# Moving the low-part subtractions of the weight operands from GpSimd to the Vector engine for the stick-breaking steps

A Trainium2 kernel in raw Bass, reviewed for correctness before it was run.

## The reference

~~~python
import math
import jax, jax.numpy as jnp
from jax import lax
import numpy as np
D_MODEL = 1024
BATCH = 1
SEQ = 1024
DEPTH = 1
CHUNK = 64
HEAD_DIM = 64
SWA_Q_HEADS = 8
SWA_KV_HEADS = 2
SWA_GROUP = SWA_Q_HEADS // SWA_KV_HEADS
SWA_WIDTH = SWA_Q_HEADS * HEAD_DIM
SWA_KV_WIDTH = SWA_KV_HEADS * HEAD_DIM
SWA_WINDOW = 128
SWA_WINDOW_CHUNKS = SWA_WINDOW // CHUNK
SB_HEADS = 8
SB_WIDTH = SB_HEADS * HEAD_DIM
SB_BLOCK = 128
ROPE_THETA = 10000.0
LN_EPS = 1e-5
DEEPNORM_ALPHA = (2.0 * DEPTH) ** 0.25
DEEPNORM_BETA = (8.0 * DEPTH) ** -0.25
COL_SIZES = (SWA_WIDTH, SWA_KV_WIDTH, SWA_KV_WIDTH, SWA_WIDTH,
             SB_WIDTH, SB_WIDTH, SB_WIDTH, SB_WIDTH,
             D_MODEL, D_MODEL)
IN_WIDTH = sum(COL_SIZES)
kernel_name = "hybrid_swa_sink_stickbreaking_gated_deepnorm"
def rope(x, positions):
    half = HEAD_DIM // 2
    inv_freq = ROPE_THETA ** (-jnp.arange(half, dtype=jnp.float32) / half)
    ang = positions.astype(jnp.float32)[:, None] * inv_freq[None, :]
    cos = jnp.cos(ang)[None, :, None, :]
    sin = jnp.sin(ang)[None, :, None, :]
    x1 = x[..., :half].astype(jnp.float32)
    x2 = x[..., half:].astype(jnp.float32)
    out = jnp.concatenate([x1 * cos - x2 * sin, x2 * cos + x1 * sin], axis=-1)
    return out.astype(x.dtype)
def swa_sink_attention(q, k, v, sinks):
    B, S = q.shape[0], q.shape[1]
    nc = S // CHUNK
    W = SWA_WINDOW_CHUNKS
    qc = q.reshape(B, nc, CHUNK, SWA_KV_HEADS, SWA_GROUP, HEAD_DIM)
    def band(t):
        tc = t.reshape(B, nc, CHUNK, SWA_KV_HEADS, HEAD_DIM)
        tp = jnp.pad(tc, ((0, 0), (W - 1, 0), (0, 0), (0, 0), (0, 0)))
        return jnp.concatenate([tp[:, i:i + nc] for i in range(W)], axis=2)
    kb, vb = band(k), band(v)
    scores = jnp.einsum('bcqhgd,bckhd->bchgqk', qc, kb).astype(jnp.float32) * (HEAD_DIM ** -0.5)
    chunk_idx = jnp.arange(nc)[:, None]
    key_chunk_off = (jnp.arange(W * CHUNK) // CHUNK)[None, :]
    key_valid = (chunk_idx - (W - 1) + key_chunk_off) >= 0
    scores = jnp.where(key_valid[None, :, None, None, None, :], scores, -jnp.inf)
    sink = jnp.broadcast_to(
        sinks.astype(jnp.float32).reshape(SWA_KV_HEADS, SWA_GROUP)[None, None, :, :, None, None],
        scores.shape[:-1] + (1,))
    probs = jax.nn.softmax(jnp.concatenate([scores, sink], axis=-1), axis=-1)[..., :-1]
    out = jnp.einsum('bchgqk,bckhd->bcqhgd', probs.astype(v.dtype), vb)
    return out.reshape(B, S, SWA_WIDTH)
def stick_breaking_attention(q, k, v):
    B, S, H, D = q.shape
    nb = S // SB_BLOCK
    kpos = jnp.arange(S)
    qb = q.reshape(B, nb, SB_BLOCK, H, D).transpose(1, 0, 3, 2, 4)
    def one_block(args):
        q_blk, blk = args
        qpos = blk * SB_BLOCK + jnp.arange(SB_BLOCK)
        z = jnp.einsum('bhtd,bshd->bhts', q_blk, k).astype(jnp.float32) * (D ** -0.5)
        causal = kpos[None, :] < qpos[:, None]
        log_keep = jnp.where(causal, -jax.nn.softplus(z), 0.0)
        between = lax.cumsum(log_keep, axis=3, reverse=True) - log_keep
        w = jnp.where(causal, jnp.exp(jax.nn.log_sigmoid(z) + between), 0.0)
        return jnp.einsum('bhts,bshd->bhtd', w.astype(v.dtype), v)
    out = lax.map(one_block, (qb, jnp.arange(nb)))
    return out.transpose(1, 0, 3, 2, 4).reshape(B, S, H * D)
def layer_norm(x, g, b):
    xf = x.astype(jnp.float32)
    mu = jnp.mean(xf, axis=-1, keepdims=True)
    var = jnp.mean(jnp.square(xf - mu), axis=-1, keepdims=True)
    y = (xf - mu) * lax.rsqrt(var + LN_EPS) * g.astype(jnp.float32) + b.astype(jnp.float32)
    return y.astype(x.dtype)
def hybrid_layer(x, w_in, b_in, sinks, w_up_a, w_up_b, w_out, ln_g, ln_b):
    B, S, _ = x.shape
    h = jnp.einsum('bsd,de->bse', x, w_in) + b_in
    split_points = [int(p) for p in np.cumsum(COL_SIZES)[:-1]]
    q_a, k_a, v_a, gate_a, q_b, k_b, v_b, gate_b, mg_a, mg_b = jnp.split(h, split_points, axis=-1)
    positions = jnp.arange(S)
    q_a = rope(q_a.reshape(B, S, SWA_Q_HEADS, HEAD_DIM), positions)
    k_a = rope(k_a.reshape(B, S, SWA_KV_HEADS, HEAD_DIM), positions)
    v_a = v_a.reshape(B, S, SWA_KV_HEADS, HEAD_DIM)
    o_a = swa_sink_attention(q_a, k_a, v_a, sinks) * jax.nn.silu(gate_a)
    y_a = jnp.einsum('bse,ed->bsd', o_a, w_up_a)
    o_b = stick_breaking_attention(q_b.reshape(B, S, SB_HEADS, HEAD_DIM),
                                   k_b.reshape(B, S, SB_HEADS, HEAD_DIM),
                                   v_b.reshape(B, S, SB_HEADS, HEAD_DIM))
    o_b = o_b * jax.nn.silu(gate_b)
    y_b = jnp.einsum('bse,ed->bsd', o_b, w_up_b)
    merged = jax.nn.sigmoid(mg_a) * y_a + jax.nn.sigmoid(mg_b) * y_b
    sub = jnp.einsum('bsd,de->bse', merged, w_out)
    return layer_norm(DEEPNORM_ALPHA * x + sub, ln_g, ln_b)
def setup_inputs(seed: int = 0) -> dict:
    key = jax.random.key(seed)
    ks = jax.random.split(key, 9)
    f32 = jnp.float32
    x = jax.random.normal(ks[0], (BATCH, SEQ, D_MODEL), f32)
    w_in = jax.random.normal(ks[1], (DEPTH, D_MODEL, IN_WIDTH), f32) * D_MODEL ** -0.5
    b_in = 0.02 * jax.random.normal(ks[2], (DEPTH, IN_WIDTH), f32)
    sinks = 0.5 * jax.random.normal(ks[3], (DEPTH, SWA_Q_HEADS), f32)
    w_up_a = jax.random.normal(ks[4], (DEPTH, SWA_WIDTH, D_MODEL), f32) * (SWA_WIDTH ** -0.5) * DEEPNORM_BETA
    w_up_b = jax.random.normal(ks[5], (DEPTH, SB_WIDTH, D_MODEL), f32) * (SB_WIDTH ** -0.5) * DEEPNORM_BETA
    w_out = jax.random.normal(ks[6], (DEPTH, D_MODEL, D_MODEL), f32) * (D_MODEL ** -0.5) * DEEPNORM_BETA
    ln_g = 1.0 + 0.02 * jax.random.normal(ks[7], (DEPTH, D_MODEL), f32)
    ln_b = 0.02 * jax.random.normal(ks[8], (DEPTH, D_MODEL), f32)
    return {"x": x, "w_in": w_in, "b_in": b_in, "sinks": sinks, "w_up_a": w_up_a,
            "w_up_b": w_up_b, "w_out": w_out, "ln_g": ln_g, "ln_b": ln_b}
def reference(x, w_in, b_in, sinks, w_up_a, w_up_b, w_out, ln_g, ln_b):
    for l in range(DEPTH):
        x = hybrid_layer(x, w_in[l], b_in[l], sinks[l], w_up_a[l], w_up_b[l],
                         w_out[l], ln_g[l], ln_b[l])
    return x
_drawn_inputs = setup_inputs
def setup_inputs(seed=0):
    import zlib
    import numpy as np
    out = dict(_drawn_inputs(seed))
    spreads = {}
    factors = {'b_in': 8.0, 'sinks': 8.0, 'w_up_a': 4.056, 'ln_g': 2.862, 'ln_b': 2.991}
    for name, (base, spread) in spreads.items():
        noise = np.random.default_rng([zlib.crc32(name.encode()), seed]).standard_normal(out[name].shape)
        drawn = base * np.exp(spread * noise) if base else spread * noise
        out[name] = __import__('jax').numpy.asarray(drawn.astype(out[name].dtype))
    for name, factor in factors.items():
        out[name] = (out[name] * factor).astype(out[name].dtype)
    return out
~~~

## The kernel before

This version passed the check below.

Parts that the change does not touch are left out, as marked.

~~~python
from contextlib import ExitStack
import numpy as np
import concourse.bass as bass
from concourse import mybir
F32 = mybir.dt.float32
F32R = mybir.dt.float32r
ACT = mybir.ActivationFunctionType
ALU = mybir.AluOpType
AX_X = mybir.AxisListType.X
P = 128
SEQ = 1024
D = 1024
HD = 64
KT = D // P
SB = SEQ // P
HALF = 512
CHUNK = 64
NCHUNK = SEQ // CHUNK
GROUP = 4
PAIRS = 4
SCALE = HD ** -0.5
ALPHA = 2.0 ** 0.25
LN_EPS = 1e-5
K_A, V_A = 0, 1
PAIR_TILES = 2
N_PAIRS = 20
UP_0 = PAIR_TILES + 2 * N_PAIRS
W_OUT = UP_0 + KT
N_TILES = W_OUT + KT
Q_PAIRS, G_PAIRS, MG_PAIR = (0, 1), (2, 3), 12
WARM_UP = 24
BETWEEN = 16
STEPS = 4 * PAIRS
ORDER = (1, 2, 6, 3, 7, 5, 4)
NP = len(ORDER)
OPERAND = {1: 0, 2: 1, 3: 2, 4: 3, 5: 4, 6: 5, 7: 6}
N_PRODUCTS = NP * N_PAIRS
WINDOW_0, WINDOW_1 = 14, 18
STEP_0 = 42
LAST_PAIR = NP * (N_PAIRS - 1)
UP_BANKS = ((2, 3, 4, 5), (6, 7, 0, 1))
BLOCKS = ((0, 0), (0, 1), (1, 1), (1, 0))
GATE_SLOT = {(0, 0): 0, (0, 1): 2, (1, 1): 4, (1, 0): 1}
# ... lines 44 to 70 left out
def slots(s):
    at = 2 * STEP_0 + NP * s
    return (at, at + 1), (at + 2,), (at + 3, at + 4), (at + 5,), (at + 6,)
def completed(s, slot):
    return [i // 2 for i in slots(s)[slot] if i % 2]
def next_parts(q):
    return {0: (q + 3, q + 4), 5: (), 6: (q + 3,)}.get(q % NP, (q + 4,)) if q < N_PRODUCTS - 4 else ()
def ring_order():
# ... lines 79 to 90 left out
RING = ring_order()
RING_AT = {key: i for i, key in enumerate(RING)}
def ring_count(i, outputs):
    return sum((kind == "o") == outputs for kind, _, _ in RING[:i])
def out_bank(s, h):
    return ((2, 3), (4, 5), (6, 7), (0, 1))[s % 4][h]
def mma3(pe, out, w_hi, w_lo, x_hi, x_lo, first, last, goes_on=False):
    pe.matmul(out, w_hi, x_hi, start=first, stop=False, skip_group_check=goes_on)
    pe.matmul(out, w_hi, x_lo, start=False, stop=False, skip_group_check=goes_on)
    return pe.matmul(out, w_lo, x_hi, start=False, stop=last, skip_group_check=goes_on)
def build(nc, xt, xn, w, bias, cos, sin, sinks, ln_g, ln_b, out):
    with ExitStack() as ctx:
        def sb(name, shape, dt=F32, where=ctx):
            return where.enter_context(nc.sbuf_tensor(name, shape, dt))
        def sem(name):
            return ctx.enter_context(nc.semaphore(name))
# ... lines 107 to 112 left out
        t_ops = sb("t_ops", [P, 3, 2, 4, HALF], F32R)
        w_hi = sb("w_hi", [P, 2, D], F32R)
        w_lo = sb("w_lo", [P, 2, D], F32R)
        raw = sb("raw", [P, 2, D])
        w_x = sb("w_x", [P, HALF])
# ... lines 118 to 169 left out
        sig_d = nc.dram_tensor("sig_d", (KT, 2, P, SEQ), F32, kind="Internal").ap()
        gate_d = nc.dram_tensor("gate_d", (GROUP, P, SEQ), F32, kind="Internal").ap()
        o_d = nc.dram_tensor("o_d", (KT, P, SEQ), F32, kind="Internal").ap()
        ps = ctx.enter_context(nc.psum_tensor("ps", [P, 8, HALF], F32))
# ... lines 174 to 182 left out
        SUM_AT = {1: (0, 0), 2: (1, 1), 3: (0, 1), 4: (1, 0)}
        SUM_OP = {1: OPERAND[5], 2: OPERAND[6], 3: OPERAND[7], 4: OPERAND[4]}
# ... lines 185 to 192 left out
        def branch(k):
            return o_t[:, k, :] if k < KT - 1 else o_b1[:]
        def ring_slot(t, q):
            return t[:, q // 2 % 2, half(q % 2)]
        def part_of(q):
            which = ORDER[q % NP]
            if which == 6:
# ... lines 200 to 233 left out
        t_lo = {t: sem(f"t_lo{t}") for t in range(1, 5)}
        part_hi, part_lo, w_sum, product_done = sem("part_hi"), sem("part_lo"), sem("w_sum"), sem("product_done")
        bank_read, block_sum, block_sig = sem("bank_read"), sem("block_sum"), sem("block_sig")
        tp_done, tp_free = sem("tp_done"), sem("tp_free")
# ... lines 238 to 266 left out
        def _(sp):
            def load_a1(i):
                if i > 0:
                    sp.wait_ge(part_lo, NP * (i - 1) + 4)
                sp.dma_start(raw[:, 0, half(1)], w[tile_of(i, 0)][:, half(1)]).then_inc(a12_in, 16)
                if i > 0:
                    sp.wait_ge(part_lo, NP * (i - 1) + 5)
                sp.dma_start(raw[:, 0, half(0)], w[tile_of(i, 0)][:, half(0)]).then_inc(a11_in, 16)
            def load_a2(i):
                if i > 0:
                    sp.wait_ge(part_lo, NP * (i - 1) + 7)
                sp.dma_start(raw[:, 1, :], w[tile_of(i, 1)]).then_inc(a2_in, 16)
            def swap_halves(i, b):
# ... lines 280 to 321 left out
            def load_w(n):
                if n < UP_0 + 2:
                    sp.wait_ge(part_lo, LAST_PAIR + (5, 7)[n - UP_0])
                elif n < UP_0 + 4:
                    sp.wait_ge(o_done, 2 * STEPS)
# ... lines 327 to 371 left out
            for s in range(STEPS):
                for place in range(5):
                    for q in completed(s, place):
                        after(q)
                    if s % 4 == 0 and s > 0 and place == 2:
                        p = s // 4 - 1
                        sp.wait_ge(o_set, 8 * (p + 1))
# ... lines 379 to 408 left out
            sp.wait_ge(m_set, 2 * KT)
            sp.dma_start(g_bc, ln_g).then_inc(ln_in, 16)
            sp.dma_start(b_bc, ln_b).then_inc(ln_in, 16)
            for n in range(UP_0 + 4 + KT, N_TILES):
                load_w(n)
            sp.wait_ge(wo_lo, KT - 1)
            def store_rows(s):
                for h in range(2):
                    if s < SB - 1:
                        sp.wait_ge(ln_out, 2 * s + h + 1)
                    else:
                        sp.wait_ge(ln_last, h + 1)
                    sp.dma_start(out[s][:, half(h)], o_t[:, 2 + s % 2, half(h)]).then_inc(out_done[s % 2], 16)
            for s in range(SB):
                if s >= 2:
                    sp.wait_ge(r_set, 2 * (s - 1))
                sp.dma_start(raws[s % 2], xn[s]).then_inc(xn_in[s % 2], 16)
                if s >= 2:
                    store_rows(s - 2)
            store_rows(SB - 2)
            store_rows(SB - 1)
            sp.wait_ge(out_done[0], 32 * (SB // 2))
            sp.wait_ge(out_done[1], 32 * (SB // 2))
        @block.gpsimd
        def _(pool):
            pool.memset(ident[:], 0.0).then_inc(ones_set, 1)
            pool.wait_ge(ones_set, 1)
            pool.affine_select(out=ident[:], in_=ident[:], compare_op=ALU.not_equal, fill=1.0, base=0,
                               pattern=[[-1, P]], channel_multiplier=1).then_inc(masks, 1)
            def low_weights(n):
                pool.wait_ge(hi_done, whole(n) + 1)
                at = ring_half(n)
                pool.tensor_tensor(w_lo[:, at, :], raws[raw_buffer(n)], w_hi[:, at, :].bitcast(F32),
                                   ALU.subtract).then_inc(lo_done, 1)
            def low_part(q):
                pool.wait_ge(part_hi, q + 1)
                pool.tensor_tensor(ring_slot(w_lo, q), part_of(q), ring_slot(w_hi, q).bitcast(F32),
                                   ALU.subtract).then_inc(part_lo, 1)
            def fourth_sum(i):
                if i == 0:
                    pool.wait_ge(x_lo_done, 2 * KT)
                pool.wait_ge(t_raw[2], i + 1)
                o = x_raw(1, 0, i)
                pool.tensor_tensor(o, o, x_raw(1, 1, i), ALU.subtract).then_inc(t_raw[4], 1)
            def cut_causal(s, small):
                i = 2 * s + small
                kp, bt = (keep_small, beta_small) if small else (keep_big, beta_big)
                n = min(P, P * unit(s, small)[1] - 1)
                for h in range(2):
                    pool.wait_ge(keep_set, 2 * i + h + 1)
                    kp_d = kp[:, h, 0:n]
                    pool.affine_select(out=kp_d, in_=kp_d, compare_op=ALU.is_gt, fill=1.0, base=0,
                                       pattern=[[1, n]], channel_multiplier=-1).then_inc(keep_cut, 1)
                pool.wait_ge(beta_set, i + 1)
                bt_d = bt[:, :, 0:P]
                pool.affine_select(out=bt_d, in_=bt_d, compare_op=ALU.is_gt, fill=0.0, base=0,
                                   pattern=[[0, 2], [1, P]], channel_multiplier=-1).then_inc(beta_cut, 1)
            fourth_sum(0)
            low_part(0)
            low_part(1)
            fourth_sum(1)
            low_part(2)
            for q in range(STEP_0):
                for n in next_parts(q):
                    low_part(n)
            for s in range(STEPS):
                cut_causal(s, False)
                for place in range(2):
                    for q in completed(s, place):
                        for n in next_parts(q):
                            low_part(n)
                cut_causal(s, True)
                for place in range(2, 5):
                    for q in completed(s, place):
                        for n in next_parts(q):
                            low_part(n)
            for q in range(STEP_0 + NP * STEPS // 2, N_PRODUCTS):
                for n in next_parts(q):
                    low_part(n)
            for n in range(UP_0, W_OUT + 1):
                low_weights(n)
            pool.wait_ge(ln_in, 32)
            for s in range(SB - 1):
                if s >= 2:
                    pool.wait_ge(out_done[s % 2], 32 * (s // 2))
                for h in range(2):
                    y = o_t[:, 2 + s % 2, half(h)]
                    pool.wait_ge(ln_norm, 2 * s + h + 1)
                    pool.tensor_tensor(y, o_t[:, s % 2, half(h)], g_bc[:, half(h)], ALU.mult).then_inc(ln_gain, 1)
                    pool.wait_ge(ln_gain, 2 * s + h + 1)
                    pool.tensor_tensor(y, y, b_bc[:, half(h)], ALU.add).then_inc(ln_out, 1)
        @block.scalar
        def _(act):
            def b_of(n, lo=0, hi=P):
                return bias_c[lo:hi, n:n + 1]
            def tile_used(n):
                if n < UP_0:
                    act.wait_ge(product_done, N_PRODUCTS - 2 * (UP_0 - 1 - n))
                else:
                    act.wait_ge(up_done, n - UP_0 + 1)
            def weight_hi(n):
                act.wait_ge(raw_in[raw_buffer(n)], 16 * raw_loads(n))
                tile_used(n - 2)
                act.activation(w_hi[:, ring_half(n), :], raws[raw_buffer(n)], ACT.Copy).then_inc(hi_done, 1)
            def part_high(q):
                i, which = q // NP, ORDER[q % NP]
                if which == 1:
                    act.wait_ge(a11_in, 16 * (i + 1))
                elif which == 2:
                    act.wait_ge(a12_in, 16 * (i + 1))
                elif which == 4:
                    act.wait_ge(a2_in, 16 * (i + 1))
                else:
                    act.wait_ge(w_sum, 4 * i + {7: 1, 6: 2, 3: 3, 5: 4}[which])
                if q < 4:
                    act.wait_ge(half_done, (3, 3, 4, 4)[q])
                else:
                    act.wait_ge(product_done, q - 3)
                act.activation(ring_slot(w_hi, q), part_of(q), ACT.Copy).then_inc(part_hi, 1)
            def keys_swap(h):
                act.wait_ge(half_done, halves_done(K_A, h))
                for q in range(4):
                    o = 32 * (q ^ 1)
                    act.activation(sw[o:o + 32, h, :], ps[32 * q:32 * q + 32, h, :], ACT.Identity,
                                   bias=b_of(K_A, 32 * q, 32 * q + 32)).then_inc(swapped, 1)
            def value_half(h):
                act.wait_ge(half_done, halves_done(V_A, h))
                act.activation(v_t[:, half(h)], ps[:, 2 + h, :], ACT.Identity, bias=b_of(V_A)).then_inc(v_read, 1)
            def first_weights_hi(n, h):
                act.wait_ge((raw_in if h else first_in)[n], 16)
                act.activation(w_hi[:, n, half(h)], raw[:, n, half(h)],
                               ACT.Copy).then_inc(hi_done if h else first_hi, 1)
            def sum_hi(t):
                if t == 4:
                    act.wait_ge(half_done, 4)
                for i in range(2):
                    act.wait_ge(t_raw[t], i + 1)
                    act.activation(op_hi[SUM_OP[t]][:, 2 * i:2 * i + 2, :], x_raw(*SUM_AT[t], i),
                                   ACT.Copy).then_inc(t_hi[t], 1)
            def room(i, pos):
                m, nh = {0: (0, 0), 2: (0, 1), 4: (1, 1), 6: (1, 0)}[pos]
                if i == Q_PAIRS[1] and pos == 0:
                    act.wait_ge(t_lo[1], 2)
# ... lines 552 to 652 left out
            def split_next(q):
# ... lines 654 to 657 left out
                if WINDOW_0 > q >= NP + 2 and q - NP - 2 < 4:
                    window_group(q - NP - 2)
                for n in next_parts(q):
                    part_high(n)
                if q == STEP_0 - 2:
# ... lines 663 to 754 left out
            for s in range(STEPS):
                betas(s, False)
                for q in completed(s, 0):
                    read_bank(q)
                if s > 0:
                    turned_blocks(s - 1, True, (0, 1))
                for q in completed(s, 0):
                    split_next(q)
                for q in completed(s, 1):
                    after(q)
                betas(s, True)
                if s % 4 == 0 and s > 0:
                    gate_b_sigmoid(s // 4)
                for q in completed(s, 2):
                    read_bank(q)
                if s % 4 == 0 and s > 0:
                    turned_values(s // 4)
                turned_blocks(s, False, (0, 1))
                for q in completed(s, 2):
                    split_next(q)
                for q in completed(s, 3):
                    read_bank(q)
                turned_blocks(s, False, (2, 3))
                for q in completed(s, 3):
                    split_next(q)
                for q in completed(s, 4):
                    after(q)
            after(STEP_0 + NP * STEPS // 2)
# ... lines 783 to 813 left out
                    act.activation(o_t[:, s % 2, half(h)], o_t[:, s % 2, half(h)], ACT.Identity,
                                   bias=st[:, 4:5], scale=st[:, 3:4]).then_inc(ln_norm, 1)
        @block.vector
        def _(dve):
            def first_weights_lo(n, h):
                dve.wait_ge(hi_done if h else first_hi, n + 1)
                dve.tensor_tensor(w_lo[:, n, half(h)], raw[:, n, half(h)], w_hi[:, n, half(h)].bitcast(F32),
                                  ALU.subtract).then_inc(lo_done if h else first_lo, 1)
            def sum_raw(t):
                for i in range(2):
                    o = x_raw(*SUM_AT[t], i)
                    if t == 1:
                        dve.wait_ge(x_lo_done, 2 * KT)
                        dve.tensor_tensor(o, x_raw(0, 1, i), o, ALU.subtract).then_inc(t_raw[t], 1)
                    elif t == 3:
                        dve.wait_ge(t_raw[1], i + 1)
                        dve.tensor_tensor(o, x_raw(1, 1, i), o, ALU.subtract).then_inc(t_raw[t], 1)
                    else:
                        dve.wait_ge(t_raw[3], i + 1)
                        dve.tensor_tensor(o, o, x_raw(0, 0, i), ALU.subtract).then_inc(t_raw[t], 1)
            def sum_lo(t):
                for i in range(2):
                    dve.wait_ge(t_hi[t], i + 1)
                    at = SUM_OP[t]
                    part = slice(2 * i, 2 * i + 2)
                    dve.tensor_tensor(op_lo[at][:, part, :], x_raw(*SUM_AT[t], i), op_hi[at][:, part, :].bitcast(F32),
                                      ALU.subtract).then_inc(t_lo[t], 1)
            def rotate_keys(h):
                k_ = ka[:, half(h)]
                dve.wait_ge(swapped, 4 * (h + 1))
                dve.scalar_tensor_tensor(out=k_, in0=ps[:, h, :], scalar=bias_c[:, K_A:K_A + 1],
                                         in1=cos_t[:, half(h)], op0=ALU.add, op1=ALU.mult).then_inc(k_cos, 1)
                dve.tensor_tensor(sw[:, h, :], sw[:, h, :], sin_t[:, half(h)], ALU.mult).then_inc(sin_mul, 1)
                dve.wait_ge(k_cos, h + 1)
                dve.wait_ge(sin_mul, h + 1)
                dve.tensor_tensor(k_, k_, sw[:, h, :], ALU.add).then_inc(rope_done, 1)
            def rotate_block(i, b):
                m, nh = BLOCKS[b]
                r = rope_at(i, b)
                o, s_ = block_at(i, m, nh), other_half(b)
                dve.wait_ge(swap_in[b], 64 * (i - Q_PAIRS[0] + 1))
                dve.tensor_tensor(s_, s_, sin_t[:, half(nh)], ALU.mult).then_inc(sin_mul, 1)
                dve.tensor_tensor(o, o, like_block(i, cos_t[:, half(nh)]), ALU.mult).then_inc(cos_mul, 1)
                dve.wait_ge(sin_mul, r + 1)
                dve.wait_ge(cos_mul, r - 1)
                dve.tensor_tensor(o, o, like_block(i, s_), ALU.add).then_inc(rope_done, 1)
            def add_block(i, k):
                m, nh = ((0, 0), (0, 1), (0, 1), (1, 1))[k]
                e = 3 * i + (0, 1, 2, 2)[k]
                o = block_at(i, m, nh)
                dve.wait_ge(bank_read, NP * i + (2, 4, 6, 6)[k])
                if k == 2:
                    dve.wait_ge(block_sum, 4 * i + 2)
                dve.tensor_tensor(o, o, like_block(i, tmp[:, e % 2, :]), ALU.add).then_inc(block_sum, 1)
            def weight_sums(i, first):
                a11, a12, a21, a22 = (raw[:, m, half(kh)] for m in range(2) for kh in range(2))
                if first:
                    dve.wait_ge(a2_in, 16 * (i + 1))
                    dve.wait_ge(part_lo, NP * i + 1)
                    dve.tensor_tensor(a11, a11, a21, ALU.subtract).then_inc(w_sum, 1)
                    dve.wait_ge(w_sum, 4 * i + 1)
                    dve.tensor_tensor(w_x[:], a22, a11, ALU.subtract).then_inc(w_sum, 1)
                else:
                    dve.wait_ge(part_lo, NP * i + 2)
                    dve.wait_ge(w_sum, 4 * i + 2)
                    dve.tensor_tensor(a12, a12, w_x[:], ALU.subtract).then_inc(w_sum, 1)
                    dve.tensor_tensor(a21, a21, a22, ALU.add).then_inc(w_sum, 1)
            def gate_b_product(p):
                for h in range(2):
                    o = o_b[p % 2][:, half(h)]
                    dve.wait_ge(gate_sig, 2 * p + h + 1)
                    dve.tensor_tensor(o, o, sig_g[:, h, :], ALU.mult).then_inc(gate_set, 1)
            def gate_a_product(a):
                dve.wait_ge(ga_sig, a + 1)
                dve.tensor_tensor(v_t[:], v_t[:], o_b0[:], ALU.mult).then_inc(ga_mul, 1)
                dve.wait_ge(o_back[a], 16)
                dve.wait_ge(ga_mul, a + 1)
                dve.tensor_tensor(o_t[:, a, :], o_t[:, a, :], v_t[:], ALU.mult).then_inc(ga_set, 1)
            def branch_lo(k):
                dve.wait_ge(oh_done, k + 1)
                dve.tensor_tensor(r_of(op_lo, k), halves(branch(k)), r_of(op_hi, k).bitcast(F32),
                                  ALU.subtract).then_inc(ol_done, 1)
            def after(q):
                i, pos = q // NP, q % NP
                if i - 1 in Q_PAIRS and pos < 3:
                    rotate_block(i - 1, pos + 1)
                for k in {1: (0,), 3: (1,), 5: (2, 3)}.get(pos, ()):
                    add_block(i, k)
                if pos in (4, 5) and i + 1 < N_PAIRS:
                    weight_sums(i + 1, pos == 4)
                if i in Q_PAIRS and pos == 3:
                    rotate_block(i, 0)
                if q == STEP_0 - 1:
                    gate_b_product(0)
                if pos == 4 and i - MG_PAIR - 3 in range(GROUP):
                    gate_a_product(i - MG_PAIR - 3)
                if i == N_PAIRS - 1 and pos < 4:
                    for k in (2 * pos, 2 * pos + 1):
                        branch_lo(k)
            dve.memset(eps_c[:], LN_EPS).then_inc(eps_set, 1)
            first_weights_lo(0, 0)
            for h in range(2):
                for k in range(KT):
                    if h == 0 and k == 2:
                        first_weights_lo(0, 1)
                    dve.wait_ge(x_hi_done, KT * h + k + 1)
                    dve.tensor_tensor(x_lo[:, k, half(h)], xr[:, k, half(h)], x_hi[:, k, half(h)].bitcast(F32),
                                      ALU.subtract).then_inc(x_lo_done, 1)
                if h == 0:
                    first_weights_lo(1, 0)
                    first_weights_lo(1, 1)
            dve.wait_ge(const_in, 32)
            dve.tensor_scalar(nsink_c[:], sink_c[:], -1.0, None, ALU.mult).then_inc(sink_set, 1)
            sum_raw(1)
            sum_raw(3)
            sum_raw(2)
            dve.wait_ge(rope_in, 32)
            rotate_keys(0)
            weight_sums(0, True)
            sum_lo(2)
            weight_sums(0, False)
            rotate_keys(1)
            sum_lo(3)
            sum_lo(1)
            sum_lo(4)
            for q in range(WINDOW_1):
                after(q)
            def prob_norm(c):
                keys = P if c < NCHUNK - 1 else CHUNK
                sm = small[:, c % 2 * 3:c % 2 * 3 + 3, :]
                dve.wait_ge(za_exp, 5 * (c + 1))
                dve.tensor_tensor(sm[:, 2, 0:4], sm[:, 2, 0:4], sm[:, 2, 4:8], ALU.add).then_inc(za_sum, 1)
                dve.wait_ge(za_sum, 2 * c + 1)
                dve.reciprocal(sm[:, 2, 0:4], sm[:, 2, 0:4]).then_inc(za_sum, 1)
                dve.wait_ge(za_sum, 2 * c + 2)
                pr = prob[:, c % 3, :].rearrange("p (a k) -> p a k", k=P)[:, :, 0:keys]
                dve.tensor_tensor(pr, pr, sm[:, 2, 0:4].unsqueeze(2).to_broadcast([P, 4, keys]),
                                  ALU.mult).then_inc(za_p, 1)
            dve.wait_ge(sink_set, 1)
            for c in range(NCHUNK + 3):
                if 1 <= c <= NCHUNK:
                    prob_norm(c - 1)
                if c < NCHUNK:
                    keys = P if c < NCHUNK - 1 else CHUNK
                    sm = small[:, c % 2 * 3:c % 2 * 3 + 3, :]
                    dve.wait_ge(za_done, c + 1)
                    at = 2 + 2 * (c % 2)
                    z = ps[:, at:at + 2, 0:2 * P].rearrange("p g (a k) -> p g a k", k=P)
                    dve.tensor_reduce(sm[:, 0, 4:8].rearrange("p (g a) -> p g a", g=2), z[:, :, :, 0:keys],
                                      AX_X, ALU.max).then_inc(za_max, 1)
                    dve.wait_ge(za_max, c + 1)
                    dve.scalar_tensor_tensor(out=sm[:, 0, 0:4], in0=sm[:, 0, 4:8], scalar=-SCALE,
                                             in1=nsink_c[:], op0=ALU.mult, op1=ALU.min).then_inc(za_bias, 1)
                    dve.wait_ge(za_bias, 2 * c + 1)
                    dve.tensor_tensor(sm[:, 1, 0:4], sm[:, 0, 0:4], sink_c[:], ALU.add).then_inc(za_bias, 1)
                if c < NCHUNK + 2:
                    after(WINDOW_1 + c)
                if c >= 3:
                    i = c - 3
                    dve.wait_ge(oa_done, i + 1)
                    if i % 2 == 0 and i >= 4:
                        dve.wait_ge(oa_out[i // 2 % 2], 16 * (i // 4))
                    dve.tensor_copy(oa_st[:, i // 2 % 2, :, CHUNK * (i % 2):CHUNK * (i % 2 + 1)],
                                    ps[:, 7, 0:4 * CHUNK].rearrange("p (a t) -> p a t", t=CHUNK)
                                    ).then_inc(oa_free, 1)
            def break_sticks(s, small):
                i = 2 * s + small
                w = P * unit(s, small)[1]
                kp, bt = (keep_small, beta_small) if small else (keep_big, beta_big)
                for h in range(2):
                    dve.wait_ge(keep_cut, 2 * i + h + 1)
                    stick = kp[:, h, 0:w - 1]
                    dve.tensor_tensor_scan(stick, stick, stick, 1.0, ALU.mult,
                                           ALU.bypass).then_inc(scanned, 1)
                dve.wait_ge(beta_cut, i + 1)
                dve.wait_ge(scanned, 2 * (i + 1))
                for at in range(0, w - 1, HALF):
                    keys = slice(at + 1, min(w, at + HALF + 1))
                    past = slice(at, min(w - 1, at + HALF))
                    dve.tensor_tensor(bt[:, :, keys], bt[:, :, keys], kp[:, :, past], ALU.mult).then_inc(w_ready, 1)
            def gated_out(s, small):
                i = 2 * s + small
                p, t = s // 4, unit(s, small)[0]
                o = o_b[p % 2][:, P * t:P * (t + 1)]
                dve.wait_ge(o_done, i + 1)
                if s % 4 == 0:
                    dve.wait_ge(gate_set, 2 * p + 2)
                dve.tensor_tensor(o, o, ps[:, 6 + RING_AT["o", i, 0] % 2, 0:P], ALU.mult).then_inc(o_set, 1)
            for q in range(window_end, STEP_0):
                after(q)
            for s in range(STEPS):
                break_sticks(s, False)
                if s > 0:
                    gated_out(s - 1, True)
                for place in range(2):
                    for q in completed(s, place):
                        after(q)
                break_sticks(s, True)
                if s % 4 == 0 and s > 0:
                    gate_b_product(s // 4)
                for place in range(2, 5):
                    for q in completed(s, place):
                        after(q)
                gated_out(s, False)
            after(STEP_0 + NP * STEPS // 2)
            after(STEP_0 + NP * STEPS // 2 + 1)
            gated_out(STEPS - 1, True)
            for q in range(STEP_0 + NP * STEPS // 2 + 2, N_PRODUCTS):
                after(q)
            def merge(j):
                dve.wait_ge(up_done, j + 1)
                dve.wait_ge(sig_in[j % 2], 32 * (j // 2 + 1))
                banks = UP_BANKS[j % 2]
                for h in range(2):
                    sig_a, sig_b = sig_m[:, 4 * (j % 2) + h, :], sig_m[:, 4 * (j % 2) + 2 + h, :]
                    dve.tensor_tensor(sig_a, sig_a, ps[:, banks[h], :], ALU.mult).then_inc(ya_mul, 1)
                    dve.tensor_tensor(sig_b, sig_b, ps[:, banks[2 + h], :], ALU.mult).then_inc(yb_mul, 1)
                    dve.wait_ge(ya_mul, 2 * j + h + 1)
                    dve.wait_ge(yb_mul, 2 * j + h + 1)
                    dve.tensor_tensor(o_t[:, j, half(h)], sig_a, sig_b, ALU.add).then_inc(m_set, 1)
            def merged_lo(k):
                dve.wait_ge(mh_done, k + 1)
                dve.tensor_tensor(m_of(k, 1), halves(o_t[:, k, :]), m_of(k, 0).bitcast(F32),
                                  ALU.subtract).then_inc(ml_done, 1)
            def w_out_lo(k):
                dve.wait_ge(wo_hi, k)
                dve.tensor_tensor(r_of(op_lo, k), halves(raws[raw_buffer(W_OUT + k)]),
                                  r_of(op_hi, k).bitcast(F32), ALU.subtract).then_inc(wo_lo, 1)
            for j in range(KT):
                merge(j)
                if 0 < j < KT - 1:
                    merged_lo(j - 1)
            w_out_lo(1)
            merged_lo(KT - 2)
            w_out_lo(2)
            merged_lo(KT - 1)
            for k in range(3, KT):
                w_out_lo(k)
            dve.wait_ge(ml_done, KT)
            dve.wait_ge(ln_in, 32)
            chain = 0
            for s in range(SB):
                r = o_t[:, s % 2, :]
                y = o_t[:, 2 + s % 2, :]
                st = small[:, s % 2, :]
                bn = small[:, 4 + 2 * (s % 2):6 + 2 * (s % 2), 0:6]
                dve.wait_ge(xn_in[s % 2], 16 * (s // 2 + 1))
                for h in range(2):
                    dve.wait_ge(r_psum, 2 * s + h + 1)
                    if s >= 2:
                        dve.wait_ge(ln_gain, 2 * (s - 2) + h + 1)
                    dve.scalar_tensor_tensor(out=r[:, half(h)], in0=raws[s % 2][:, half(h)], scalar=ALPHA,
                                             in1=ps[:, out_bank(s, h), :], op0=ALU.mult,
                                             op1=ALU.add).then_inc(r_set, 1)
                    dve.wait_ge(r_set, 2 * s + h + 1)
                    dve.bn_stats(bn[:, h, :], r[:, half(h)]).then_inc(ln_chain, 1)
                chain += 2
                dve.wait_ge(ln_chain, chain)
                dve.bn_aggr(st[:, 0:2], bn).then_inc(ln_var, 1)
                if s == SB - 1:
                    break
                dve.wait_ge(ln_std, s + 1)
                dve.reciprocal(st[:, 3:4], st[:, 2:3]).then_inc(ln_chain, 1)
                chain += 1
                dve.wait_ge(ln_chain, chain)
                dve.scalar_tensor_tensor(out=st[:, 4:5], in0=st[:, 0:1], scalar=-1.0, in1=st[:, 3:4],
                                         op0=ALU.mult, op1=ALU.mult).then_inc(ln_nb, 1)
            dve.wait_ge(out_done[s % 2], 32 * (s // 2))
            dve.wait_ge(ln_var, SB)
            for h in range(2):
                dve.scalar_tensor_tensor(out=y[:, half(h)], in0=r[:, half(h)], scalar=st[:, 0:1],
                                         in1=g_bc[:, half(h)], op0=ALU.subtract,
                                         op1=ALU.mult).then_inc(ln_chain, 1)
                if h == 0:
# ... lines 1088 to 1095 left out
        def _(pe):
# ... lines 1097 to 1099 left out
            def first_half(n, h):
                bank = 2 + h if n == V_A else h
                for k in range(KT):
# ... lines 1103 to 1113 left out
                    wk = slice(P * k, P * (k + 1))
                    last = mma3(pe, ps[:, bank, :], w_hi[:, n, wk], w_lo[:, n, wk], x_hi[:, k, half(h)],
                                x_lo[:, k, half(h)], k == 0, k == KT - 1)
                last.then_inc(half_done, 1)
            def half_product(u):
                q, part = u // 2, u % 2
                which = ORDER[q % NP]
                if part == 0:
                    pe.wait_ge(part_lo, q + 1)
                    if q < 2:
                        pe.wait_ge(k_cos, q + 1)
# ... lines 1125 to 1130 left out
                x_h, x_l = op_hi[OPERAND[which]], op_lo[OPERAND[which]]
                w_h, w_l = ring_slot(w_hi, q), ring_slot(w_lo, q)
                goes_on = which in (6, 7, 4)
                for k in range(2 * part, 2 * part + 2):
# ... lines 1135 to 1247 left out
            def values(s, small):
# ... lines 1249 to 1258 left out
                last.then_inc(o_done, 1)
            def fill(s, place):
                for u in slots(s)[place]:
                    if u > 2 * STEP_0:
                        half_product(u)
# ... lines 1264 to 1294 left out
            def up(j):
# ... lines 1296 to 1308 left out
                for ab in range(2):
                    for k in range(4):
# ... lines 1311 to 1313 left out
                        for h in range(2):
                            wk = slice(P * kk, P * (kk + 1))
                            last = mma3(pe, ps[:, banks[2 * ab + h], :], w_hi[:, s, wk], w_lo[:, s, wk],
                                        r_of(op_hi, kk)[:, h, :], r_of(op_lo, kk)[:, h, :], k == 0, k == 3)
                last.then_inc(up_done, 1)
            for j in range(KT):
                up(j)
            def w_out_parts(k, h):
                ws = slice(HALF * h, HALF * (h + 1))
                if k == 0:
                    at = ring_half(W_OUT)
                    return w_hi[:, at, ws], w_lo[:, at, ws]
                return r_of(op_hi, k)[:, h, :], r_of(op_lo, k)[:, h, :]
            def m_parts(k, s):
# ... lines 1328 to 1373 left out
def kernel(x, w_in, b_in, sinks, w_up_a, w_up_b, w_out, ln_g, ln_b):
# ... lines 1375 to 1393 left out
    cos = np.tile(np.cos(angle), (4, 1)).astype(np.float32)
    sin = np.tile(np.concatenate([-np.sin(angle), np.sin(angle)]), (2, 1)).astype(np.float32)
# ... lines 1396 to 1403 left out
    args = [nc.dram_tensor(f"in_{k}", a.shape, mybir.dt.from_np(a.dtype), kind="ExternalInput").ap()
            for k, a in arrays.items()]
    out = nc.dram_tensor("out_0", (SB, P, D), F32, kind="ExternalOutput").ap()
# ... lines 1407 to 1410 left out
~~~

## The change

During the sixteen stick-breaking steps GpSimd both cuts the causal diagonals and forms the low halves of the split weights (`low_part`), so each kind of work delays the other. The change leaves GpSimd only `cut_causal` in that stretch. The Vector engine computes the low halves instead, directly after `after(q)` for each completed product. Before and after the steps GpSimd keeps its old share, and the same `part_lo` semaphore still tells PE, SP and the Vector engine which parts are ready.

~~~diff
--- before.py
+++ after.py
@@ -472,17 +472,9 @@
                 for n in next_parts(q):
                     low_part(n)
             for s in range(STEPS):
                 cut_causal(s, False)
-                for place in range(2):
-                    for q in completed(s, place):
-                        for n in next_parts(q):
-                            low_part(n)
                 cut_causal(s, True)
-                for place in range(2, 5):
-                    for q in completed(s, place):
-                        for n in next_parts(q):
-                            low_part(n)
             for q in range(STEP_0 + NP * STEPS // 2, N_PRODUCTS):
                 for n in next_parts(q):
                     low_part(n)
             for n in range(UP_0, W_OUT + 1):
@@ -877,8 +869,12 @@
                     dve.wait_ge(part_lo, NP * i + 2)
                     dve.wait_ge(w_sum, 4 * i + 2)
                     dve.tensor_tensor(a12, a12, w_x[:], ALU.subtract).then_inc(w_sum, 1)
                     dve.tensor_tensor(a21, a21, a22, ALU.add).then_inc(w_sum, 1)
+            def low_part(q):
+                dve.wait_ge(part_hi, q + 1)
+                dve.tensor_tensor(ring_slot(w_lo, q), part_of(q), ring_slot(w_hi, q).bitcast(F32),
+                                  ALU.subtract).then_inc(part_lo, 1)
             def gate_b_product(p):
                 for h in range(2):
                     o = o_b[p % 2][:, half(h)]
                     dve.wait_ge(gate_sig, 2 * p + h + 1)
@@ -1007,14 +1003,18 @@
                     gated_out(s - 1, True)
                 for place in range(2):
                     for q in completed(s, place):
                         after(q)
+                        for n in next_parts(q):
+                            low_part(n)
                 break_sticks(s, True)
                 if s % 4 == 0 and s > 0:
                     gate_b_product(s // 4)
                 for place in range(2, 5):
                     for q in completed(s, place):
                         after(q)
+                        for n in next_parts(q):
+                            low_part(n)
                 gated_out(s, False)
             after(STEP_0 + NP * STEPS // 2)
             after(STEP_0 + NP * STEPS // 2 + 1)
             gated_out(STEPS - 1, True)
~~~

## The check

The check is the build for the chip, then a run in the instruction-level simulator with its race detector on. The run must end, and the outputs must be finite and agree with the reference within bounds. The ways it can end:

A. it passes
B. a data race: two accesses to the same memory (SBUF, PSUM or DRAM) that nothing orders, a PSUM bank conflict among them
C. a semaphore race: a wait that different increments can meet, or an increment or clear that is not ordered with a wait and can change what the wait sees
D. deadlock or hang: instructions wait on each other for ever, whether the build finds the cycle, the simulator stops, or the run times out
E. NaN or inf turns up in an output or on the way
F. wrong values: finite, but they differ from the reference by more than the check allows
G. a read of memory that was never written or still holds another tile's data, or an access out of bounds
H. the build refuses the kernel: no space, an operand or instruction that the hardware rules do not allow, or a check of the builder such as low-precision accumulation
I. the chip stops the program with an error

## The review, before the run

**Who now produces which part.** `next_parts` runs ahead of the products. GpSimd's `range(STEP_0)` ends with q = 41, and 41 % 7 = 6 gives part 44. The steps cover half-products 84 to 195, which are products 42 to 97. The Vector engine therefore makes parts 45, 46, … up to `next_parts(97)` = (100,). GpSimd resumes with q = 98, giving parts 101 and 102. Every part is made exactly once, so the total count is right.

**`part_lo` as a counter.** It used to have one producer in program order, so `part_lo >= q + 1` meant that part q was written. It now has two producers and two handovers. The Trainium skill ("Trainium Architecture — The Big Picture") says that engines run in parallel and synchronise only through semaphores, so each handover needs an explicit edge.

**First handover, 44 (GpSimd) to 45 (Vector).** The Vector engine enters step 0 through `break_sticks(0, False)`, which waits `keep_cut >= 1`. GpSimd makes that increment after `low_part(44)` in its own queue. With in-order completion, increment 45 precedes increment 46. This one holds, though only through an unrelated semaphore.

**Second handover, 100 (Vector) to 101 (GpSimd).** This place deserves the least trust.
- GpSimd's `low_part(101)` waits only for `part_hi >= 102`, after `cut_causal(15, True)`.
- ACT's `part_high(101)` waits `product_done >= 98` and, for which = 3, `w_sum >= 59`. It should also follow the read of product 98, hence `product_done >= 99`.
- Product 98 needs only `part_lo >= 99`.
- The 59th `w_sum` comes from `weight_sums(14, False)` in `after(96)`. That follows `low_part(99)` but precedes `after(97)` and `low_part(100)` on the Vector engine.
- The cuts of step 15 depend on `betas(15, True)`, which is also earlier.

No shown line makes GpSimd's increment for 101, or for 102, follow the Vector engine's increment for 100. With 100 increments made (parts 0 to 99), the increment to 101 can come from either engine. SP's `load_a1(15)` wait of `7 * 14 + 4` = 102 is then ambiguous: parts 101 and 102 can meet it without part 100.

A hidden edge could exist if PE waited for `o_set >= 31` (`gated_out(15, False)`, after `low_part(100)`) before product 98. The order on ACT, `read_bank` of place 0 before `turned_blocks(s - 1, True, …)`, suggests that those transposes follow product 98. The edge is therefore unlikely.

**Data in `w_lo`, `w_hi`, `raw`, `w_x`.** Slot reuse is safe: `part_high(q)` waits `product_done >= q - 3`, and `low_part` waits on `part_hi`. Vector reads of `a12`, `a21` and `w_x` follow its own `weight_sums` through `w_sum`, ACT and `part_hi`. `weight_sums` overwrites operands only behind `part_lo`.

**Deadlock.** `weight_sums(i + 1, True)` needs part 7(i+1), made after q = 7i + 3. The `False` half needs the next part, made after q = 7i + 4. Both precede it in the Vector queue. Before `gated_out(s - 1, True)`, PE needs parts up to (at + 2)//2. For even `at`, parts up to at/2 + 2 exist; for odd `at`, up to (at + 5)/2. Both suffice. ACT emits `part_high` in the same order of q. No cycle was found.

**Shapes, dtype, space, numerics.** The moved instruction is the same fp32 subtraction with the same views and no new buffer. All operands are full-partition SBUF. No PSUM is touched.

On timing alone the numbers would probably be right, because part 100 is normally ready well before product 98 ends. A detector that judges by ordering should still object.

Chances: A 14%, B 7%, C 70%, D 4%, E 1%, F 2%, G 1%, H 1%, I 0%.

Forecast: C

## The result

The version failed with a semaphore race.

~~~text
SemaphoreRace: SP (I-265) waits for semaphore $166 part_lo >= 102, which can be met by DVE (I-3707) (incremented it to 101), Pool (I-902) (incremented it to 102) and also by Pool (I-902) (incremented it to 102), Pool (I-904) (incremented it to 103): on hardware the wait may pass after either.
~~~

## The repair

A later version passed the same check. Against the failing version:

~~~diff
--- before.py
+++ after.py
@@ -468,18 +468,19 @@
             low_part(1)
             fourth_sum(1)
             low_part(2)
             for q in range(STEP_0):
                 for n in next_parts(q):
                     low_part(n)
             for s in range(STEPS):
                 cut_causal(s, False)
                 cut_causal(s, True)
+            pool.wait_ge(part_lo, next_parts(STEP_0 + NP * STEPS // 2)[0])
             for q in range(STEP_0 + NP * STEPS // 2, N_PRODUCTS):
                 for n in next_parts(q):
                     low_part(n)
             for n in range(UP_0, W_OUT + 1):
                 low_weights(n)
             pool.wait_ge(ln_in, 32)
             for s in range(SB - 1):
                 if s >= 2:
                     pool.wait_ge(out_done[s % 2], 32 * (s // 2))
@@ -865,18 +866,20 @@
                     dve.tensor_tensor(a11, a11, a21, ALU.subtract).then_inc(w_sum, 1)
                     dve.wait_ge(w_sum, 4 * i + 1)
                     dve.tensor_tensor(w_x[:], a22, a11, ALU.subtract).then_inc(w_sum, 1)
                 else:
                     dve.wait_ge(part_lo, NP * i + 2)
                     dve.wait_ge(w_sum, 4 * i + 2)
                     dve.tensor_tensor(a12, a12, w_x[:], ALU.subtract).then_inc(w_sum, 1)
                     dve.tensor_tensor(a21, a21, a22, ALU.add).then_inc(w_sum, 1)
             def low_part(q):
+                if q == next_parts(STEP_0)[0]:
+                    dve.wait_ge(part_lo, q)
                 dve.wait_ge(part_hi, q + 1)
                 dve.tensor_tensor(ring_slot(w_lo, q), part_of(q), ring_slot(w_hi, q).bitcast(F32),
                                   ALU.subtract).then_inc(part_lo, 1)
             def gate_b_product(p):
                 for h in range(2):
                     o = o_b[p % 2][:, half(h)]
                     dve.wait_ge(gate_sig, 2 * p + h + 1)
                     dve.tensor_tensor(o, o, sig_g[:, h, :], ALU.mult).then_inc(gate_set, 1)
             def gate_a_product(a):
~~~

## Which parts matter

Each of these was run through the same check:

- only the part of the repair at lines 477 to 477 (from `for q in range(STEP_0 + NP * STEPS // 2, N_PRODUCTS):`) of the failing version: passed the check
- only the part of the repair at lines 874 to 874 (from `dve.wait_ge(part_hi, q + 1)`) of the failing version: failed with a semaphore race, as before

## Why

**The fault.** `part_lo` counts finished low halves, and every printed waiter reads `part_lo >= q + 1` as "part q is written". That reading needs the increments to come in part order. With one producer the queue gave that order. After the change there are two producers:

- GpSimd's `range(STEP_0)` ends with q = 41. Since 41 % 7 = 6, its last part is 44. It has made 45 increments, for parts 0 to 44.
- The steps complete products 42 to 97. The Vector engine's new loops make parts 45 to `next_parts(97)` = (100,). That is 56 increments, and the total is 101.
- GpSimd resumes at `STEP_0 + NP * STEPS // 2` = 98. `next_parts(98)` is (101, 102).

At the second handover, GpSimd's `low_part(101)` waits only for `part_hi >= 102`. `part_hi` comes from ACT, and no printed line makes it depend on the Vector engine having finished `low_part(100)`. The nearest printed edge is `w_sum >= 59`, needed by `part_high(101)`. It comes from `weight_sums(14, False)` in `after(96)`, which stands before `low_part(100)` in the Vector queue.

**The message.** SP's wait for 102 is the first wait of `load_a1(15)`: `NP * (i - 1) + 4` = 7 * 14 + 4. By the counts above, the Vector increment to 101 belongs to part 100. GpSimd's increments to 102 and 103 belong to parts 101 and 102. After the first 100 increments, the last two that SP needs can be parts 100 and 101, or parts 101 and 102. Those are the two sets the tool names.

**The repair.** `pool.wait_ge(part_lo, next_parts(STEP_0 + NP * STEPS // 2)[0])` is `part_lo >= 101`. GpSimd's own 45 increments and all 56 of the Vector engine's are needed to reach it, so only one set of increments can meet it. Every later GpSimd increment then follows part 100, and a count of n again means parts 0 to n − 1. This is a missing ordering edge put in place, so it cures the fault and does more than silence the check. This line alone passed.

The Vector line, `if q == next_parts(STEP_0)[0]: dve.wait_ge(part_lo, q)`, waits for 45 at the first handover. Alone it left the same failure, and the version without it passed. That handover is already ordered: `cut_causal(0, False)` follows `low_part(44)` in the GpSimd queue, and `break_sticks(0, False)` waits for `keep_cut` before the Vector engine reaches `low_part(45)`. The line makes that order direct and does not depend on the unrelated cut, but it has no part in this failure.

**What is not settled.** The tool stopped at SP's wait. Whether PE's `pe.wait_ge(part_lo, q + 1)` for product 100 would have been reported too is not run. That wait for 101 has the same flaw by the code shown, but lines of PE and ACT are left out and could hold an edge for it. Which order the increments would take under other timing is also not run.

## On a chip

The reported SP wait looks harmless, since a count of 102 without part 100 still includes part 101, the last reader of the `raw` half that SP overwrites. This rests on the printed code and on "Trainium Architecture — The Big Picture", which says engines run in parallel and synchronise only through semaphores.

## The review in hindsight

The forecast was right and so was the cause. The deciding step was to treat `part_lo` as a counter whose meaning needs one order of increments, then to examine each change of producer separately. It closed the first handover through `keep_cut` and left the second open: "No shown line makes GpSimd's increment for 101, or for 102, follow the Vector engine's increment for 100." The runs of the repair's parts agree on both points.

It also named the exact wait that the tool reported, `load_a1(15)` at 102, with the right alternative set, parts 101 and 102. It traced the `w_sum >= 59` edge far enough to see that it stops just before `low_part(100)`.

One thing it left unexamined is the consequence of the ambiguous SP wait. By the map `{7: 1, 6: 2, 3: 3, 5: 4}` and `weight_sums`, the half that SP reloads has been read once part 101 is done. This does not affect the letter.

## What to carry to other kernels

When work that increments a counting semaphore moves to another engine for part of a kernel, list the last increment before and the first increment after each change of producer, and find the wait that orders that pair. A correct total is not enough, because `>= n` stands for n particular items only if no other increments can make up that count. At a handover without such an edge, let the new producer wait for the count the old one must reach, and check that no other increments can meet that wait. Check each handover by itself: here one was already ordered through another semaphore and the other was not.
